# A change to a kernel

A Trainium2 kernel in raw Bass. Each change is traced through the code before it is run; then its result is given, and at the end why.

## The inputs

From the reference program:

~~~python
D_MODEL = 1024
BATCH = 1
SEQ = 1024
DEPTH = 2
DEC_BATCH = 1
DEC_SEQ = 64
PAST_LEN = 128
CHUNK = 64
D_CONV = D_MODEL
CONV_W = 3
RET_HEADS = 4
RET_DK = D_MODEL // 8
RET_DV = D_MODEL // 4
D_QK = RET_HEADS * RET_DK
D_RV = RET_HEADS * RET_DV
IN_SIZES = (D_CONV, D_CONV, D_CONV, D_CONV, D_QK, D_QK, D_RV, D_RV, D_MODEL, D_MODEL)
D_IN = sum(IN_SIZES)
ROPE_BASE = 10000.0
EPS = 1e-6
kernel_name = "gated_shortconv_retention_stream_step"
_drawn_inputs = setup_inputs
def setup_inputs(seed: int = 0) -> dict:
    key = jax.random.key(seed)
    ks = jax.random.split(key, 12)
    f32 = jnp.float32
    x_prompt = jax.random.normal(ks[0], (BATCH, SEQ, D_MODEL), f32)
    x_sample = jax.random.normal(ks[1], (DEC_BATCH, DEC_SEQ, D_MODEL), f32)
    state_conv = jax.random.normal(ks[2], (DEPTH, DEC_BATCH, CONV_W - 1, D_CONV), f32)
    state_ret = 0.5 * jax.random.normal(ks[3], (DEPTH, DEC_BATCH, RET_HEADS, RET_DK, RET_DV), f32)
    norm_g = 1.0 + 0.02 * jax.random.normal(ks[4], (DEPTH, D_MODEL), f32)
    w_in = jax.random.normal(ks[5], (DEPTH, D_MODEL, D_IN), f32) * D_MODEL ** -0.5
    conv_w = jax.random.normal(ks[6], (DEPTH, CONV_W, D_CONV), f32) * CONV_W ** -0.5
    w_a = jax.random.normal(ks[7], (DEPTH, D_CONV, D_MODEL), f32) * D_CONV ** -0.5
    w_r = jax.random.normal(ks[8], (DEPTH, D_RV, D_MODEL), f32) * D_RV ** -0.5
    w_o = jax.random.normal(ks[9], (DEPTH, D_MODEL, D_MODEL), f32) * D_MODEL ** -0.5
    final_g = 1.0 + 0.02 * jax.random.normal(ks[10], (D_MODEL,), f32)
    return {"x_prompt": x_prompt, "x_sample": x_sample, "state_conv": state_conv,
            "state_ret": state_ret, "norm_g": norm_g, "w_in": w_in, "conv_w": conv_w,
            "w_a": w_a, "w_r": w_r, "w_o": w_o, "final_g": final_g}
def setup_inputs(seed=0):
    import zlib
    import numpy as np
    out = dict(_drawn_inputs(seed))
    spreads = {}
    factors = {}
    for name, (base, spread) in spreads.items():
        noise = np.random.default_rng([zlib.crc32(name.encode()), seed]).standard_normal(out[name].shape)
        drawn = base * np.exp(spread * noise) if base else spread * noise
        out[name] = __import__('jax').numpy.asarray(drawn.astype(out[name].dtype))
    for name, factor in factors.items():
        out[name] = (out[name] * factor).astype(out[name].dtype)
    return out
~~~

## The kernel

This version passes the check below. Parts that the changes do not touch are left out, as marked.

~~~python
import concourse.bass as bass
from concourse import mybir
from contextlib import ExitStack
F32 = mybir.dt.float32
F32R = mybir.dt.float32r
BF16 = mybir.dt.bfloat16
ALU = mybir.AluOpType
ACT = mybir.ActivationFunctionType
P = 128
D = 1024
KT = D // P
SEQ, DEC, PAST = 1024, 64, 128
LAYERS = 2
HEADS, DK, DV = 4, 128, 256
CHUNK = 128
NCH = SEQ // CHUNK
SAMP = SEQ
TAIL = SAMP + DEC
COLS = TAIL
U_SAMP = SEQ + 2
BANK = 512
# ... lines 22 to 25 left out
EPS = 1e-6
Y_POOL = (2, 5)
Y_DVE = (0, 1, 3, 4, 6, 7, 8)
HC, B_, C_, ZA, Q_, K_, V_, ZR, GA, GR = 0, 1024, 2048, 3072, 4096, 4608, 5120, 6144, 7168, 8192
# ... lines 30 to 32 left out
NPAR = 96
NG = 4
PAIRS = [(kind, m) for m in range(KT) for kind in "AB"] + [(kind, h) for h in range(HEADS) for kind in "VZK"] \
    + [("G", m) for m in range(NG // 2, KT)]
NP = len(PAIRS)
U_G, U_A, U_R, U_O, NU = 0, NG, NG + 8, NG + 16, NG + 24
# ... lines 39 to 42 left out
def pair_columns(n):
    kind, m = PAIRS[n]
    return {"A": (HC + m * P, C_ + m * P), "B": (B_ + m * P, ZA + m * P), "V": (V_ + m * DV, V_ + m * DV + P),
# ... lines 46 to 74 left out
ACT_OUTS = [NG + sum(len(stores_of(i)) for i in range(n) if PAIRS[i][0] == "G") for n in range(NP + 1)]
def pair_count(l, n):
    return l * ((NP + 1 - n % 2) // 2) + n // 2 + 1
def build(nc, x_prompt, x_sample, state_conv, state_ret, norm_g, w_in, conv_w, w_a, w_r, w_o, final_g,
          rope_c, head_c, ident_c, y_prompt, y_sample, conv_p, ret_p, conv_s, ret_s, x_keep):
    with ExitStack() as ctx:
# ... lines 81 to 85 left out
        def place(name, shape, dtype, offset=None):
            n = 2 if dtype == BF16 else 4
            for s in shape[1:]:
                n *= s
            if offset is None:
                offset = at[0]
                at[0] += (n + 31) // 32 * 32
            return nc.alloc_sbuf_tensor_at(name, shape, dtype, offset=base + offset)
        TILE = COLS * 4
        QUAD = 4 * TILE
        QB12, QB11, QB21, QB22, QT = 0, QUAD, 2 * QUAD, 3 * QUAD, 4 * QUAD
        quad_at = {B11: QB11, B21: QB21, B22: QB22, T1_: QT, T2_: QT + QUAD, T3_: QT + 2 * QUAD, T4_: QT + 3 * QUAD, "B12": QB12}
        t_hi, t_lo, t_raw = {}, {}, {}
        for i, a in quad_at.items():
            t_hi[i] = place(f"t{i}_hi", [P, 4, HALF], F32R, offset=a)
            t_lo[i] = place(f"t{i}_lo", [P, 4, HALF], F32R, offset=a + QUAD // 2)
            if i in (T1_, T2_, T3_, T4_):
                t_raw[i] = place(f"t{i}_raw", [P, 4, HALF], F32, offset=a + QUAD // 2)
# ... lines 104 to 110 stand in the diff
        def split_tiles(name, places):
            return [(place(f"{name}_hi{k}", [P, COLS], F32R, offset=a), place(f"{name}_lo{k}", [P, COLS], F32R, offset=a + TILE),
                     place(f"{name}_raw{k}", [P, COLS], F32, offset=a + TILE)) for k, a in enumerate(places)]
        prod = split_tiles("prod", [QT + k * 2 * TILE for k in range(KT)])
        merged = split_tiles("m", [QT + k * 2 * TILE for k in range(KT)])
        raw_at = at[0]
        at[0] += 4 * P * KT * 4
        ring = at[0]
        at[0] += 7 * 4 * P * 4 * 2
        w_pair = [place(f"w_pair{b}", [P, 2, KT, P], F32, offset=raw_at + b * 2 * P * KT * 4) for b in range(2)]
        w_raw = [place(f"w_raw{s}", [P, D], F32, offset=raw_at + s * D * 4) for s in range(2)]
        s_hi = [place(f"s_hi{j}", [P, 4, P], F32R, offset=ring + j * 4096) for j in range(7)]
        s_lo = [place(f"s_lo{j}", [P, 4, P], F32R, offset=ring + j * 4096 + 2048) for j in range(7)]
        w_hi = [place(f"w_hi{s}", [P, D], F32R, offset=ring + s * 8192) for s in range(2)]
        w_lo = [place(f"w_lo{s}", [P, D], F32R, offset=ring + s * 8192 + 4096) for s in range(2)]
        u_at = at[0]
        U = place("U", [P, COLS + 8], F32)
        X0 = U[:, 2:2 + COLS]
        x1_t = place("X1", [P, COLS], F32)
        X1 = x1_t[:, :]
        XB = (X0, X1)
        par_rows = place("par_rows", [P, P], F32, offset=u_at + 64)
        snaps_at = at[0]
        snap = [place(f"snap{i}", [P, HALF], F32) for i in range(4)]
        acc = place("acc", [P, COLS], F32, offset=snaps_at)
        sq = place("sq", [P, COLS], F32, offset=snaps_at + TILE)
# ... lines 137 to 142 stand in the diff
        sB = place("sB", [P, 4, P], F32)
        hc = place("hc", [P, HEADS, NHC], F32, offset=sums_at)
        junk = [place(f"junk{c}", [P, DV], BF16, offset=sums_at + HEADS * NHC * 4 + c * 512) for c in range(4)]
        at[0] = max(at[0], sums_at + HEADS * NHC * 4 + 2048)
        rs_at = at[0]
        rs = place("rs", [P, COLS], F32)
        decayed = place("decayed", [P, NCH, CHUNK], F32, offset=rs_at)
        ident = place("ident", [P, P], F32)
        ones = place("ones", [P, P], F32)
        par = place("par", [P, NPAR], F32)
        conv_keep = place("conv_keep", [P, 2, 2, KT], F32)
        sums = place("sums", [P, 9], F32)
        means = place("means", [P, 9], F32)
# ... lines 156 to 160 left out
        I = ident[:, :]
# ... lines 162 to 166 left out
        z = [place(f"z{v}", [P, COLS], F32, offset=QB12 + v * TILE) for v in range(2)]
        K_lo = place("K_lo", [P, NCH, DK], F32R, offset=QB12 + 2 * TILE)
        Pr_hi = place("Pr_hi", [P, NCH, CHUNK], F32R, offset=QB12 + 2 * TILE + 4096)
        Pr = place("Pr", [P, NCH + 1, CHUNK], F32, offset=QB12 + 2 * TILE + 4096)
        V_lo = place("V_lo", [P, NCH, DV], F32R, offset=ring + 4 * 4096)
        Pr_lo = place("Pr_lo", [P, NCH, CHUNK], F32R, offset=ring + 6 * 4096)
# ... lines 173 to 177 left out
        V_hi = [place(f"V_hi{b}", [P, NCH, DV], F32R, offset=a) for b, a in enumerate((v0_at, v1_at))]
        V = [place(f"V{b}", [P, NCH + 1, DV], F32, offset=a) for b, a in enumerate((v0_at, v1_at))]
        K_hi = place("K_hi", [P, NCH, DK], F32R, offset=k_at)
        K = place("K", [P, NCH + 1, DK], F32, offset=k_at)
        S = place("S", [P, NCH + 2, DV], F32, offset=s_at)
        S_lo = place("S_lo", [P, NCH - 1, DV], F32R, offset=s_at)
        o = split_tiles("o", [QB22, QB11, QB22 + 2 * TILE, QB11 + 2 * TILE, QB12 + 2 * TILE, ring + 4 * 4096,
                              QB21, QB21 + 2 * TILE])
        a_out = X1
        ps = ctx.enter_context(nc.psum_tensor("ps", [P, 8, BANK], F32))
        psf = ps[:, :, :].rearrange("p b n -> p (b n)")
        def slot(s):
            return ps[:, 3 * s:3 * s + 3, 0:THIRD]
        def region(r):
            return ps[:, r:r + 2, 0:PART]
        def parts(a):
            return a.rearrange("p (c n) -> p c n", n=PART)
        def slot_pieces(s):
            return ((ps[:, 3 * s:3 * s + 2, 0:THIRD], lambda a: a[:, 0:2 * THIRD].rearrange("p (c n) -> p c n", c=2)),
                    (ps[:, 3 * s + 2, 0:LAST], lambda a: a[:, 2 * THIRD:COLS]))
# ... lines 198 to 204 left out
        k_s = ps[0:DEC, 5, 0:DK]
        v_s = ps[0:DEC, 5, DK:DK + DV]
        score_s = ps[0:DEC, 5, DK + DV:DK + DV + DEC]
        kv_s = ps[:, 5, 0:DV]
        out_s = ps[0:DEC, 5, DV:2 * DV]
        o_s = ps[:, 6, 0:2 * DEC].rearrange("p (v n) -> p v n", v=2)
        def sem(name):
            return ctx.enter_context(nc.semaphore(name))
        ident_loaded, consts_loaded, ones_set = sem("ident_loaded"), sem("consts_loaded"), sem("ones_set")
        rows_loaded = [sem(f"rows_loaded{c}") for c in range(NCH + 1)]
        set_once, act_table = sem("set_once"), sem("act_table")
        params_turned, params_ready = sem("params_turned"), sem("params_ready")
        rows_turned, rows_squared = sem("rows_turned"), sem("rows_squared")
        x_cols_act, x_cols_dve = sem("x_cols_act"), sem("x_cols_dve")
# ... lines 219 to 234 left out
        act_high, act_ready = sem("act_high"), sem("act_ready")
# ... lines 236 to 238 left out
        mean_ready, norm_power, diag_ready = sem("mean_ready"), sem("norm_power"), sem("diag_ready")
# ... lines 240 to 263 left out
        def chunk_cols(c):
            return (c * CHUNK, CHUNK) if c < NCH else (SAMP, DEC)
# ... lines 266 to 272 left out
        def _(sp):
# ... lines 274 to 276 left out
            sp.dma_start(x1_t[0:DEC, 0:D], x_sample[0]).then_inc(rows_loaded[NCH], 16)
# ... lines 278 to 287 left out
                sp.dma_start(w_raw[u % 2][:, :].rearrange("p (k n) -> p k n", k=KT), column_tile(w, l, col)).then_inc(raw_loaded[u % 2], 16)
            def prepared(l, n):
                g = l * NP + n
                sp.wait_ge(s_added, 4 * g + 4)
                sp.wait_ge(s_low_dve, 3 * g + 3)
            def load_pair(l, n):
                if n >= 2:
                    prepared(l, n - 2)
                elif n == 0:
                    sp.wait_ge(weights_split, l * NU + U_G + NG)
                for i, col in enumerate(pair_columns(n)):
# ... lines 299 to 304 stand in the diff
                    sp.wait_ge(x_stored[k + 4 * j], 16 * (l + 1))
                    sp.dma_start(xs[b][j][:, :], x_keep[:, k + 4 * j, :]).then_inc(xs_loaded[b], 16)
            def store_pair(l, n):
                for i, (what, m, b) in enumerate(stores_of(n)):
                    if what in ("ga", "gr"):
                        sp.wait_ge(out_act, l * ACT_OUTS[NP] + ACT_OUTS[n] + i + 1)
                    else:
                        sp.wait_ge(out_dve, l * DVE_OUTS[NP] + DVE_OUTS[n] + i + 1)
                    sp.dma_start(kept[what][m], E[b][:, :]).then_inc(e_stored[b], 16)
            def load_kv(l, h):
                kept_there(sp, "k", l, h)
# ... lines 316 to 333 left out
            def gate_there(what, l, m):
                if m < NG // 2:
                    sp.wait_ge(g0_stored[what == "gr"], 16 * (NG // 2 * l + m + 1))
# ... lines 337 to 348 left out
            def load_merge(l, m):
                if m == 0:
                    sp.wait_ge(a_gated, l * KT + KT)
                elif m == 1:
# ... lines 353 to 363 left out
            def load_x(l, m):
                sp.wait_ge(x_stored[m], 16 * (l + 1))
                if l < LAYERS - 1:
                    if m < 2:
                        sp.wait_ge(merged_sum, l * KT + KT - 1 + m)
                    else:
                        sp.wait_ge(x_stored[m - 2], 16 * (l + 2))
                        sp.wait_ge(act_ready, (l + 1) * KT + m - 1)
# ... lines 372 to 384 left out
            for l in range(LAYERS):
# ... lines 386 to 393 left out
                for idx in range(2, NG):
# ... lines 395 to 400 left out
                for i in range(2, NG):
                    store_gate(l, i)
                for n in range(NP):
                    if n + 2 < NP:
                        load_pair(l, n + 2)
                    elif n + 2 == NP:
# ... lines 407 to 474 left out
                if l == LAYERS - 1:
# ... lines 476 to 479 left out
                    sp.dma_start(X1[:, 0:D], final_g.rearrange("(a n) -> a n", a=1).to_broadcast([P, D])).then_inc(g_loaded, 16)
# ... lines 481 to 483 left out
                for m in range(KT):
                    if m + 2 < KT:
                        load_unit(l, U_O + m + 2)
                    elif l < LAYERS - 1:
# ... lines 488 to 493 left out
            for c in (0, 1, 3, 4, 2, 6, 7, 5, 8):
# ... lines 495 to 500 left out
                else:
                    sp.dma_start(y_sample[0], y_rows[0:DEC, c, :]).then_inc(y_stored, 16)
# ... lines 503 to 506 left out
        def _(pool):
# ... lines 508 to 512 left out
            def split(l, idx):
# ... lines 514 to 518 left out
                elif u >= 2:
                    pool.wait_ge(unit_done, u - 1)
                tt(w_hi[s][:, :], w_raw[s][:, :], zero[:, 0:1].to_broadcast([P, D]), ALU.add).then_inc(weights_hi, 1)
                pool.wait_ge(weights_hi, u + 1)
                tt(w_lo[s][:, :], w_raw[s][:, :], w_hi[s][:, :].bitcast(F32), ALU.subtract).then_inc(weights_split, 1)
            def quadrant(l, n, i, k):
                return w_pair[n % 2][:, i, 4 * k:4 * k + 4, :]
            def low(l, n, j, src):
                g = l * NP + n
                pool.wait_ge(s_high, 7 * g + j + 1)
                tt(s_lo[j][:, :, :], src, s_hi[j][:, :, :].bitcast(F32), ALU.subtract).then_inc(s_low_pool, 1)
            def prepare_first(l, n):
# ... lines 531 to 536 left out
                tt(sA[:, :, :], quadrant(l, n, 1, 0), quadrant(l, n, 1, 1), ALU.add).then_inc(s_added, 1)
# ... lines 538 to 550 left out
            def norm_rstd(k):
                pool.wait_ge(mean_ready, k + 1)
                tt(power[:, :], means[:, :], neg_half[:, :], ALU.pow).then_inc(norm_power, 1)
            def o_pow(n, part, rows, c0, count):
                pool.wait_ge(o_mean, 3 * n + part + 1)
                tt(power[0:rows, c0:c0 + count], means[0:rows, c0:c0 + count],
                   neg_half[0:rows, c0:c0 + count], ALU.pow).then_inc(o_power, 1)
            for l in range(LAYERS):
# ... lines 559 to 565 left out
                for idx in range(2, NG):
# ... lines 567 to 572 left out
                for h in range(HEADS):
                    hn = l * HEADS + h
                    split(l, U_A + 2 * h + 2)
                    o_pow(hn, 0, DEC, 8, 1)
# ... lines 577 to 583 left out
            norm_rstd(LAYERS)
            pool.wait_ge(g_loaded, 16)
            for i, c in enumerate(Y_POOL):
                pool.wait_ge(y_scaled, i + 1)
                tt(y_rows[:, c, :], y_rows[:, c, :], X1[:, 0:D], ALU.mult).then_inc(y_gained, 1)
        @block.scalar
        def _(act):
            act.dma_start(par_rows[PG:PG + 16, :], norm_g.rearrange("l (k p) -> (l k) p", p=P)).then_inc(consts_loaded, 16)
            act.dma_start(par_rows[PW:PW + 48, :], conv_w.rearrange("l w (k p) -> (l w k) p", p=P)).then_inc(consts_loaded, 16)
            act.dma_start(par_rows[PS:PS + 32, :], state_conv.rearrange("l b r (k p) -> (l b r k) p", p=P)).then_inc(consts_loaded, 16)
# ... lines 594 to 610 stand in the diff
            def high_h(l, k, src):
                scale = par[:, PG + l * KT + k:PG + l * KT + k + 1]
                for half, i in enumerate((B11, "B12") if k < 4 else (B21, B22)):
                    do(t_hi[i][:, k % 4, :], src[:, half * HALF:(half + 1) * HALF], ACT.Copy, scale=scale).then_inc(act_high, 1)
            def copy_rstd(k):
                act.wait_ge(rstd_spread, k + 1)
                do(rs[:, 0:SEQ], psf[:, 4 * BANK:4 * BANK + SEQ], ACT.Copy).then_inc(rstd_copied, 1)
                do(rs[:, SEQ:COLS], ps[:, 7, 0:DEC], ACT.Copy).then_inc(rstd_copied, 1)
            def scale_xs(l, k):
                b = 1 - k % 2
                act.wait_ge(xs_loaded[b], 32 * (2 * l + k // 2 + 1))
                m = PG + l * KT + k
                do(xs[b][0][:, :], xs[b][0][:, :], ACT.Copy, scale=par[:, m:m + 1]).then_inc(xs_scaled, 1)
            def high_t(l, k):
                for i, order in ((T1_, 1), (T3_, 2), (T2_, 3), (T4_, 4)):
                    act.wait_ge(t_added, 16 * l + 4 * k + order)
                    do(t_hi[i][:, k, :], t_raw[i][:, k, :], ACT.Copy).then_inc(t_high, 1)
            def gate_first(l, i):
                act.wait_ge(g_scaled, 16 * l + i + 1)
                do(XB[i % 2], XB[i % 2], ACT.Sigmoid).then_inc(out_act, 1)
            def high_w(l, n, j):
                g = l * NP + n
                src = {M1: (0, 0), M2: (0, 1), M4: (1, 1)}.get(j)
                if n == 0:
                    if j < 4:
                        act.wait_ge(unit_done, l * NU + (U_G + NG - 1 if j < 2 else U_G + NG))
# ... lines 637 to 640 left out
                if src is not None:
                    act.wait_ge(pair_loaded[n % 2], 32 * pair_count(l, n))
                    a = w_pair[n % 2][:, src[0], 4 * src[1]:4 * src[1] + 4, :]
# ... lines 644 to 646 left out
                do(s_hi[j][:, :, :], a, ACT.Copy).then_inc(s_high, 1)
            def take(l, n, i):
# ... lines 649 to 654 left out
                do(parts(snap[i][:, :]), region((0, 4, 0, 0)[i]), ACT.Copy).then_inc(snapped, 1)
            def swap(l, n, j):
# ... lines 657 to 659 left out
                do(E[2 + j][0:64, :], E[j][64:128, :], ACT.Copy).then_inc(swapped, 1)
                do(E[2 + j][64:128, :], E[j][0:64, :], ACT.Copy).then_inc(swapped, 1)
            def finish(l, n):
                kind, m = PAIRS[n]
                t = l * KT + m
                if kind == "A":
                    act.wait_ge(u_ready, t + 1)
                    own = par[:, PW + l * 24 + 16 + m:PW + l * 24 + 16 + m + 1]
                    do(X1[:, 0:SEQ], U[:, 2:2 + SEQ], ACT.Identity, scale=own)
                    do(X1[:, SAMP:TAIL], U[:, 2 + U_SAMP:2 + U_SAMP + DEC], ACT.Identity, scale=own).then_inc(conv_first, 1)
                elif kind == "B":
                    act.wait_ge(za_scaled, t + 1)
                    do(E[1][:, :], E[3][:, :], ACT.Sigmoid).then_inc(za_gate, 1)
                elif kind == "Z":
                    for j in range(2):
                        act.wait_ge(z_scaled, 2 * (l * HEADS + m) + j + 1)
                        do(XB[1 - j], E[2 + j][:, :], ACT.Sigmoid).then_inc(z_gate, 1)
                elif kind == "K":
                    swap(l, n, 1)
                elif kind == "G":
                    for j, b in enumerate(pair_buffers(n)):
                        act.wait_ge(g_scaled, 16 * l + 2 * m + j + 1)
                        do(E[b][:, :], E[b][:, :], ACT.Sigmoid).then_inc(out_act, 1)
            def high_prod(l, k):
                act.wait_ge(prod_loaded[k], 16 * (l + 1))
                do(prod[k][0][:, :], prod[k][2][:, :], ACT.Copy).then_inc(prod_high, 1)
            def take_a(l, m):
# ... lines 687 to 692 left out
                for psum, cols in slot_pieces(0):
                    i = do(cols(a_out), psum, ACT.Copy)
                i.then_inc(a_taken, 1)
            def squares(n, part, rows, c0, srcs):
                act.wait_ge(o_squared, 3 * n + part)
                for j, src in enumerate(srcs):
                    i = do(junk[j][0:rows, :], src, ACT.Square, accum_out=sums[0:rows, c0 + j:c0 + j + 1])
                i.then_inc(o_squared, 1)
            def high_q(l, h):
                act.wait_ge(q_loaded, 16 * (l * HEADS + h + 1))
                act.wait_ge(b_done, (l * HEADS + h) * NB)
                do(q_hi[:, :], qT[:, 0:SEQ], ACT.Copy).then_inc(q_high, 1)
            def high_state(hn, part):
                a, b = ((0, 3), (3, NCH - 1))[part]
                act.wait_ge(scanned, hn * NCH + b + 1)
                do(S_hi[:, a:b, :], S[:, a:b, :], ACT.Copy).then_inc(s_state_high, 1)
            def high_o(l, k):
                act.wait_ge(o_loaded[k], 16 * (l + 1))
                do(o[k][0][:, :], o[k][2][:, :], ACT.Copy).then_inc(o_high, 1)
            def high_m(l, m):
                act.wait_ge(merged_sum, l * KT + m + 1)
                do(merged[m][0][:, :], gate_in[m % 2][:, :], ACT.Copy).then_inc(m_high, 1)
            for l in range(LAYERS):
# ... lines 716 to 723 stand in the diff
                high_t(l, 1)
                gate_first(l, 1)
                scale_xs(l, 2)
                high_t(l, 2)
                scale_xs(l, 3)
                high_t(l, 3)
                high_w(l, 0, M1)
                high_w(l, 0, M2)
                for i in range(2, NG - 1):
                    gate_first(l, i)
                for j in (M5, M6, M3, M7, M4):
                    high_w(l, 0, j)
                for i in range(max(2, NG - 1), NG):
# ... lines 737 to 768 left out
                for h in range(HEADS):
# ... lines 770 to 775 left out
                    do(K_hi[:, :, :], by_chunk(sm_a), ACT.Identity, scale=hc[:, h, KDEC:KDEC + 1]).then_inc(k_high, 1)
# ... lines 777 to 780 left out
                    do(V_hi[h % 2][:, :, 0:P], by_chunk(sm_a), ACT.Copy).then_inc(v_high, 1)
# ... lines 782 to 787 left out
                    do(Pr_hi[:, :, :], decayed[:, :, :], ACT.Copy).then_inc(pr_high, 1)
                    act.wait_ge(b_done, hn * NB + S_V1 + 1)
                    do(V_hi[h % 2][:, :, P:DV], by_chunk(sm_b), ACT.Copy).then_inc(v_high, 1)
                    act.wait_ge(c_done, hn * NC_ + C_X + 1)
                    do(K[0:DEC, NCH, :], k_s, ACT.Identity, scale=hc[0:DEC, h, KDECS:KDECS + 1])
                    do(V[h % 2][0:DEC, NCH, :], v_s, ACT.Copy).then_inc(sample_copied, 1)
# ... lines 794 to 796 left out
                    squares(hn, 0, DEC, 8, [out_s])
# ... lines 798 to 808 left out
                for v in range(2):
                    do(o[6 + v][0][:, :], z[v][:, :], ACT.Copy).then_inc(o_high, 1)
                for m in range(KT):
                    high_m(l, m)
                for m in range(KT):
                    act.wait_ge(o_taken, l * KT + m + 1)
                    src = XB[m % 2] if l < LAYERS - 1 else x_end[:, m, :]
                    if l < LAYERS - 1:
                        high_h(l + 1, m, src)
                    if m == 0:
                        act.wait_ge(m_ready, l * KT + KT)
                        do(acc[:, :], src, ACT.Square).then_inc(squared, 1)
                    elif m < KT - 1:
                        act.wait_ge(ssq_added, l * (KT - 1) + m - 1)
                        do(sq[:, :], src, ACT.Square).then_inc(squared, 1)
            act.wait_ge(norm_power, LAYERS + 1)
            for c in Y_POOL:
                act.wait_ge(y_turned, c + 1)
                a = 2 * BANK * (c % 3)
                do(y_rows[:, c, :], psf[:, a:a + D], ACT.Copy, scale=power[:, c:c + 1]).then_inc(y_scaled, 1)
        @block.vector
        def _(dve):
            V_ = nc.vector
            tt, stt = V_.tensor_tensor, V_.scalar_tensor_tensor
            wrote = [0]
            def done(i):
                i.then_inc(dve_wrote, 1)
                wrote[0] += 1
                return wrote[0]
            def after(n):
                dve.wait_ge(dve_wrote, n)
            V_.memset(means[:, :], 1.0).then_inc(set_once, 1)
            for c in (1, 3, 5, 7, NCH):
                dve.wait_ge(rows_turned, c + 1)
# ... lines 843 to 852 stand in the diff
            dve.wait_ge(x_cols_dve, 5)
            def low_h(l, k, src):
                scale = par[:, PG + l * KT + k:PG + l * KT + k + 1]
                for half, i in enumerate((B11, "B12") if k < 4 else (B21, B22)):
                    dve.wait_ge(act_high, 2 * (l * KT + k) + half + 1)
                    r = stt(t_lo[i][:, k % 4, :], src[:, half * HALF:(half + 1) * HALF], scale,
                            t_hi[i][:, k % 4, :].bitcast(F32), ALU.mult, ALU.subtract)
                r.then_inc(act_ready, 1)
            def norm_means(l):
                dve.wait_ge(norm_summed, l + 1)
                V_.tensor_scalar(means[:, 0:NCH], ps[:, 3, 0:NCH], 1.0 / D, EPS, ALU.mult, ALU.add)
                d = done(V_.tensor_scalar(means[0:DEC, 8:9], ps[0:DEC, 3, 8:9], 1.0 / D, EPS, ALU.mult, ALU.add))
                after(d)
                stt(means[:, 0:NCH], ps[:, 3, 16:16 + NCH], 1.0 / D, means[:, 0:NCH], ALU.mult, ALU.add)
                stt(means[0:DEC, 8:9], ps[0:DEC, 3, 24:25], 1.0 / D, means[0:DEC, 8:9], ALU.mult, ALU.add).then_inc(mean_ready, 1)
            def norm_diag(k):
                dve.wait_ge(norm_power, k + 1)
                if k:
                    dve.wait_ge(x_stored[KT - 2], 16 * (k + 1))
                tt(X0[:, 0:SEQ].rearrange("p (c n) -> p c n", n=P), I[:, None, :].to_broadcast([P, NCH, P]),
                   power[:, 0:NCH, None].to_broadcast([P, NCH, P]), ALU.mult)
                V_.tensor_scalar(X0[0:DEC, SAMP:TAIL], I[0:DEC, 0:DEC], power[0:DEC, 8:9], None, ALU.mult).then_inc(diag_ready, 1)
            def combine_t(l, k):
                a, b = xs[1 - k % 2]
                gain = par[:, PG + l * KT + k + 4:PG + l * KT + k + 5]
                dve.wait_ge(xs_scaled, 4 * l + k + 1)
                t1, t2, t3, t4 = (t_raw[i][:, k, :] for i in (T1_, T2_, T3_, T4_))
                b11, b12, x21, x22 = a[:, 0:HALF], a[:, HALF:COLS], b[:, 0:HALF], b[:, HALF:COLS]
                tt(t1, b12, b11, ALU.subtract).then_inc(t_added, 1)
                stt(t3, x22, gain, b12, ALU.mult, ALU.subtract).then_inc(t_added, 1)
                dve.wait_ge(t_added, 16 * l + 4 * k + 1)
                stt(t2, x22, gain, t1, ALU.mult, ALU.subtract).then_inc(t_added, 1)
                dve.wait_ge(t_added, 16 * l + 4 * k + 3)
                stt(t4, x21, gain, t2, ALU.mult, ALU.subtract).then_inc(t_added, 1)
            def low_t(l, k):
                dve.wait_ge(t_added, 16 * l + 4 * k + 4)
                for order, i in enumerate((T1_, T3_, T2_, T4_)):
                    dve.wait_ge(t_high, 16 * l + 4 * k + order + 1)
                    r = tt(t_lo[i][:, k, :], t_raw[i][:, k, :], t_hi[i][:, k, :].bitcast(F32), ALU.subtract)
                r.then_inc(t_ready, 1)
            def gate_first(l, i):
# ... lines 894 to 896 left out
                if i >= 2:
                    dve.wait_ge(g0_stored[j], 16 * (NG // 2 * l + i // 2))
                elif j == 1 and l:
                    dve.wait_ge(x_stored[KT - 1], 16 * (l + 1))
                b0, b3 = G_BANKS[j][0], G_BANKS[j][3]
                tt(parts(XB[j][:, 0:3 * PART]), ps[:, b0:b0 + 3, 0:PART], parts(rs[:, 0:3 * PART]), ALU.mult)
                i = tt(XB[j][:, 3 * PART:COLS], ps[:, b3, 0:PART], rs[:, 3 * PART:COLS], ALU.mult)
                i.then_inc(g_scaled, 1)
            def low_w(l, n, j):
                g = l * NP + n
                dve.wait_ge(s_high, 7 * g + j + 1)
                src = w_pair[n % 2][:, 1, 4:8, :] if j == M4 else (sA if j == M3 else sB)[:, :, :]
                tt(s_lo[j][:, :, :], src, s_hi[j][:, :, :].bitcast(F32), ALU.subtract).then_inc(s_low_dve, 1)
            def combine(l, n, q):
# ... lines 911 to 918 left out
                tt(parts(out), psum, kept_part, ALU.add).then_inc(combined, 1)
            def tap(w, back):
                for out, u, n in ((0, 2, SEQ), (SAMP, 2 + U_SAMP, DEC)):
                    i = stt(X1[:, out:out + n], U[:, u - back:u - back + n], par[:, w:w + 1], X1[:, out:out + n], ALU.mult, ALU.add)
                return i
            def conv_input(l, n):
# ... lines 925 to 929 left out
                if m == 0:
                    for j in range(2):
                        dve.wait_ge(g0_stored[j], 16 * NG // 2 * (l + 1))
                    dve.wait_ge(conv_stored, 64 * l)
                    dve.wait_ge(set_once, 2)
                after(d)
                tt(U[:, 2:2 + SEQ], E[0][:, 0:SEQ], E[1][:, 0:SEQ], ALU.mult)
                d = done(tt(U[:, 2 + U_SAMP:2 + U_SAMP + DEC], E[0][:, SAMP:TAIL], E[1][:, SAMP:TAIL], ALU.mult))
                after(d)
                V_.tensor_copy(conv_keep[:, 0, :, m], U[:, SEQ:2 + SEQ])
                V_.tensor_copy(conv_keep[:, 1, :, m], U[:, U_SAMP + DEC:2 + U_SAMP + DEC]).then_inc(conv_kept, 1)
                s = PS + l * 16 + m
                V_.tensor_copy(U[:, 2 + SEQ:3 + SEQ], par[:, s:s + 1])
                V_.tensor_copy(U[:, 3 + SEQ:4 + SEQ], par[:, s + 8:s + 9]).then_inc(u_ready, 1)
# ... lines 944 to 950 left out
            def finish(l, n):
# ... lines 952 to 962 left out
                elif kind == "V":
                    for b in range(2):
                        tt(E[b][:, :], E[b][:, :], rs[:, :], ALU.mult).then_inc(out_dve, 1)
                elif kind == "Z":
# ... lines 967 to 972 left out
                elif kind == "K":
# ... lines 974 to 977 left out
                    for j in range(2):
# ... lines 979 to 983 left out
                        tt(E[2 + j][:, :], E[j][:, :], E[2 + j][:, :], ALU.add).then_inc(out_dve, 1)
                elif kind == "G":
# ... lines 986 to 995 left out
            def mean(hn, part, rows, c0, count):
                h = hn % HEADS
                dve.wait_ge(o_squared, 3 * hn + part + 1)
                V_.tensor_scalar(means[0:rows, c0:c0 + count], sums[0:rows, c0:c0 + count], hc[0:rows, h, OA_:OA_ + 1],
                                 EPS, ALU.mult, ALU.add).then_inc(o_mean, 1)
            def normalise(hn, part, rows, c0, count, src):
                h = hn % HEADS
                dve.wait_ge(o_power, 3 * hn + part + 1)
                d = done(V_.tensor_scalar(rstds[0:rows, c0:c0 + count], power[0:rows, c0:c0 + count], hc[0:rows, h, OB_:OB_ + 1],
                                          None, ALU.mult))
                after(d)
                i = tt(V[h % 2][0:rows, c0:c0 + count, :], src, rstds[0:rows, c0:c0 + count, None].to_broadcast([rows, count, DV]), ALU.mult)
                i.then_inc((c_free, a_free, b_free)[part], 1)
# ... lines 1009 to 1019 left out
            def scan(l, h, c):
                small = by_value((sm_a, sm_b)[c // 4])
                if c == 0:
                    i = V_.tensor_copy(S[:, 0, :], small[:, 0, :])
                else:
                    i = stt(S[:, c, :], S[:, c - 1, :], hc[:, h, G128:G128 + 1], small[:, c % 4, :], ALU.mult, ALU.add)
                return i
            def low_state(hn, part):
                a, b = ((0, 3), (3, NCH - 1))[part]
                dve.wait_ge(s_state_high, 2 * hn + part + 1)
                tt(S_lo[:, a:b, :], S[:, a:b, :], S_hi[:, a:b, :].bitcast(F32), ALU.subtract).then_inc(s_state_split, 1)
            def low_o(l, k, src):
                dve.wait_ge(o_high, l * KT + k + 1)
                tt(o[k][1][:, :], src, o[k][0][:, :].bitcast(F32), ALU.subtract).then_inc(o_ready, 1)
            for l in range(LAYERS):
# ... lines 1035 to 1049 stand in the diff
                for i in range(2, NG):
                    gate_first(l, i)
                for j in (M3, M7, M4):
                    low_w(l, 0, j)
                for n in range(NP):
                    more = n + 1 < NP
                    if n and PAIRS[n - 1][0] == "A":
                        conv_input(l, n - 1)
                        combine(l, n, 0)
                        taps_done[0] = conv_taps(l, n - 1)
                    else:
# ... lines 1061 to 1073 left out
                for h in range(HEADS):
# ... lines 1075 to 1104 left out
                    tt(Pr[0:DEC, NCH, 0:DEC], score_s, hc[0:DEC, h, MASK:MASK + DEC], ALU.mult).then_inc(c_free, 1)
# ... lines 1106 to 1120 left out
                    stt(S[:, NCH, :], S[:, NCH + 1, :], hc[:, h, G64:G64 + 1], kv_s, ALU.mult, ALU.add).then_inc(sample_state, 1)
                    mean(hn, 0, DEC, 8, 1)
                    normalise(hn, 0, DEC, 8, 1, out_s[:, None, :])
# ... lines 1124 to 1136 left out
                for m in range(KT):
# ... lines 1138 to 1144 left out
                    tt(gate_in[m % 2][:, :], gate_in[m % 2][:, :], XB[m % 2], ALU.add).then_inc(merged_sum, 1)
                    dve.wait_ge(m_high, l * KT + m + 1)
                    tt(merged[m][1][:, :], gate_in[m % 2][:, :], merged[m][0][:, :].bitcast(F32), ALU.subtract).then_inc(m_ready, 1)
                for m in range(KT):
# ... lines 1149 to 1151 left out
                    for psum, cols in slot_pieces(m % 2):
                        i = tt(cols(xm), psum, cols(xm), ALU.add)
# ... lines 1154 to 1161 left out
                    if 0 < m < KT - 1:
# ... lines 1163 to 1165 left out
                        tt(acc[:, :], acc[:, :], sq[:, :], ALU.add).then_inc(ssq_added, 1)
                norm_means(l)
            dve.wait_ge(norm_power, LAYERS + 1)
            dve.wait_ge(g_loaded, 16)
            for c in Y_DVE:
                dve.wait_ge(y_turned, c + 1)
                n = P if c < NCH else DEC
                a = 2 * BANK * (c % 3)
                stt(y_rows[0:n, c, :], psf[0:n, a:a + D], power[0:n, c:c + 1], X1[0:n, 0:D], ALU.mult, ALU.mult).then_inc(y_read, 1)
        @block.tensor
# ... lines 1176 to 1181 stand in the diff
                    pe.wait_ge((x_cols_act, x_cols_dve)[c % 2], c // 2)
                _, n = chunk_cols(c)
                src = x_rows[:, c, :] if c < NCH else X1[0:DEC, 0:D]
                for k in range(KT):
# ... lines 1186 to 1193 stand in the diff
                pe.wait_ge(o_taken, KT * (l + 1))
                for t, squares in enumerate((acc, sq)):
                    pe.wait_ge(ssq_added, l * (KT - 1) + KT - 2 + t)
                    for c in range(NCH + 1):
                        a, n = chunk_cols(c)
                        i = mm(ps[0:n, 3, 16 * t + c:16 * t + c + 1], squares[:, a:a + n], ones[:, 0:1], start=True, stop=True)
                i.then_inc(norm_summed, 1)
            def norm_spread(l):
                pe.wait_ge(diag_ready, l + 1)
                for c in range(NCH):
                    mm(psf[:, 4 * BANK + c * P:4 * BANK + (c + 1) * P], ones[:, :], X0[:, c * P:(c + 1) * P], start=True, stop=True)
                mm(ps[:, 7, 0:DEC], ones[0:DEC, :], X0[0:DEC, SAMP:TAIL], start=True, stop=True).then_inc(rstd_spread, 1)
            def gate_unit(l, i_):
                j, u = i_ % 2, l * NU + U_G + i_
                pe.wait_ge(weights_split, u + 1)
                if i_ == 0 and l:
                    pe.wait_ge(o_taken, KT * (l - 1) + KT - 1)
                if i_ == 1:
                    pe.wait_ge(rstd_copied, 2 * (l + 1))
                if i_ >= 2:
# ... lines 1214 to 1224 stand in the diff
                                   src[:, k % 4, (blk % 2) * PART:(blk % 2 + 1) * PART],
                                   start=(k == 0 and t == 0), stop=(k == KT - 1 and t == 2))
                i.then_inc(unit_done, 1)
            def product(l, n, j):
                r, operand = REGION[j], (B11, B21, T1_, T2_, B22, T3_, T4_)[j]
                for k in range(4):
                    for t, (s, b) in enumerate(((s_hi, t_hi), (s_hi, t_lo), (s_lo, t_hi))):
                        for p in range(2):
                            i = mm(ps[:, r + p, 0:PART], s[j][:, k, :], b[operand][:, k, p * PART:(p + 1) * PART],
                                   start=(FRESH[j] and k == 0 and t == 0), stop=(k == 3 and t == 2),
                                   skip_group_check=True)
                i.then_inc(product_done, 1)
            def pair(l, n):
                g = l * NP + n
                if n == 0:
                    pe.wait_ge(g_scaled, 16 * l + NG - 1)
# ... lines 1241 to 1245 left out
                if n == 0:
                    pe.wait_ge(g_scaled, 16 * l + NG)
# ... lines 1248 to 1265 left out
            def row_tile(u, slot_, k, tiles):
                hi, lo = tiles[k][0], tiles[k][1]
                for t, (w, b) in enumerate(((w_hi, hi), (w_hi, lo), (w_lo, hi))):
                    for c, cn in enumerate((THIRD, THIRD, LAST)):
                        i = mm(ps[:, 3 * slot_ + c, 0:cn], w[u % 2][:, k * P:(k + 1) * P], b[:, c * THIRD:c * THIRD + cn],
# ... lines 1271 to 1277 left out
            def turn_keys(l, h):
# ... lines 1279 to 1283 left out
                for c in range(NCH):
                    i = turn(by_chunk(sm_a)[:, c, :], kT[:, c * CHUNK:(c + 1) * CHUNK], I)
                i.then_inc(a_done, 1)
            def turn_values(l, h, v):
# ... lines 1288 to 1293 left out
                for c in range(NCH):
                    i = turn(out[:, c, :], vT[v][:, c * CHUNK:(c + 1) * CHUNK], I)
# ... lines 1296 to 1304 left out
            def sample_batch(l, h):
                pe.wait_ge(c_free, 2 * (l * HEADS + h))
                mm(score_s, kT[:, SAMP:TAIL], qT[:, SAMP:TAIL], start=True, stop=True)
                turn(k_s, kT[:, SAMP:TAIL], I)
                for v in range(2):
                    i = turn(v_s[:, v * P:(v + 1) * P], vT[v][:, SAMP:TAIL], I)
# ... lines 1311 to 1319 left out
            def sample_output(l, h):
# ... lines 1321 to 1323 left out
                mm(kv_s, K[0:DEC, NCH, :], V[h % 2][0:DEC, NCH, :], start=True, stop=True)
                mm(out_s, Pr[0:DEC, NCH, 0:DEC], V[h % 2][0:DEC, NCH, :], start=True, stop=False)
# ... lines 1326 to 1341 left out
            def turn_output_sample(hn):
                pe.wait_ge(b_free, 5 * hn + 2)
                pe.wait_ge(a_free, 3 * hn + 3)
                pe.wait_ge(c_free, 2 * hn + 2)
                for v in range(2):
                    i = mm(o_s[:, v, :], V[hn % 2][0:DEC, NCH, v * P:(v + 1) * P], I[0:DEC, 0:DEC], start=True, stop=True)
                i.then_inc(b_done, 1)
            def turn_output(hn, v):
                pe.wait_ge(b_free, 5 * hn + 3 + v)
                for c in range(NCH):
                    i = turn(by_chunk(sm_b)[:, c, :], V[hn % 2][:, c, v * P:(v + 1) * P], I)
# ... lines 1353 to 1361 stand in the diff
                for h in range(HEADS):
                    hn = l * HEADS + h
                    for step in range(2 * KT):
                        m, k = 2 * h + step // KT, step % KT
                        u = l * NU + U_A + m
                        if step == 0:
                            turn_keys(l, h)
                        elif step == 3:
                            turn_values(l, h, 0)
                        elif step == 5 and h:
                            turn_output_sample(hn - 1)
                            turn_output(hn - 1, 0)
                        elif step == 7 and h:
                            turn_output(hn - 1, 1)
                        elif step == 8:
                            scores(l, h)
                        elif step == 9:
                            turn_values(l, h, 1)
                            sample_batch(l, h)
                        elif step == 11:
                            keys_by_values(l, h, 0)
                        elif step == 12:
                            keys_by_values(l, h, 1)
                        elif step == 14:
                            sample_output(l, h)
                        elif step == 15:
# ... lines 1388 to 1434 left out
            pe.wait_ge(mean_ready, LAYERS + 1)
            for c in range(NCH + 1):
                if c - 3 in Y_POOL:
                    pe.wait_ge(y_scaled, Y_POOL.index(c - 3) + 1)
                elif c >= 3:
                    pe.wait_ge(y_read, Y_DVE.index(c - 3) + 1)
                a, n = chunk_cols(c)
                for k in range(KT):
                    o_ = 2 * BANK * (c % 3) + k * P
                    i = turn(psf[0:n, o_:o_ + P], x_end[:, k, a:a + n], I)
                i.then_inc(y_turned, 1)
_INS = ["x_prompt", "x_sample", "state_conv", "state_ret", "norm_g", "w_in", "conv_w", "w_a", "w_r", "w_o", "final_g"]
_OUTS = [(1, SEQ, D), (1, DEC, D), (LAYERS, 1, 2, D), (LAYERS, 1, HEADS, DK, DV),
         (LAYERS, 1, 2, D), (LAYERS, 1, HEADS, DK, DV)]
def shape_constants(np):
# ... lines 1450 to 1452 left out
    pos[SAMP:TAIL] = PAST + np.arange(DEC)
# ... lines 1454 to 1461 left out
    for h in range(HEADS):
# ... lines 1463 to 1465 left out
        heads[h, 0:DEC, KDECS] = g ** (DEC - 1 - i[0:DEC])
# ... lines 1467 to 1469 left out
        heads[h, :, G64] = g ** DEC
    return {"rope_c": rope, "head_c": heads, "ident_c": np.eye(P, dtype=np.float32)}
def kernel(**inputs):
# ... lines 1473 to 1485 left out
    for i, shape in enumerate(_OUTS):
# ... lines 1487 to 1491 left out
~~~

## The check

Each version is built for the chip and then run in the instruction-level simulator with its race detector on. The run must end, and the outputs must be finite and agree with the reference within bounds. A version can fail by a data race, a semaphore race, a deadlock, NaN or inf, wrong values, a read of memory that it has not written, or a refusal by the build. The simulator fills memory that was never written with NaN and refuses most reads of bytes that still belong to an earlier tile.

## Change 1, to the kernel above

~~~diff
--- before.py
+++ after.py
@@ -104,7 +104,6 @@
         at[0] = 8 * QUAD
         x_rows = place("x_rows", [P, NCH, D], F32, offset=QT)
         x = place("x", [P, KT, COLS], F32, offset=QT + 2 * QUAD)
-        row_squares = place("row_squares", [P, NCH + 1, D], BF16, offset=QB12)
         x_end = place("x_end", [P, KT, COLS], F32, offset=0)
         y_rows = place("y_rows", [P, NCH + 1, D], F32, offset=KT * TILE)
         E = [place(f"e{b}", [P, COLS], F32, offset=QB12 + b * TILE) for b in range(4)]
@@ -137,6 +136,8 @@
         xs = [[place(f"xs{b}{j}", [P, COLS], F32, offset=a + j * TILE) for j in range(2)]
               for b, a in enumerate((snaps_at, ring + 4 * 4096))]
         gate_in = [place(f"a_in{j}", [P, COLS], F32, offset=snaps_at + j * TILE) for j in range(2)]
+        row_squares = [place(f"row_squares{c}", [P, D], BF16, offset=snaps_at + c * 2048 if c < 4 else ring + 4 * 4096 + (c - 4) * 2048)
+                       for c in range(NCH + 1)]
         S_hi = place("S_hi", [P, NCH - 1, DV], F32R, offset=snaps_at)
         sums_at = at[0]
         sA = place("sA", [P, 4, P], F32)
@@ -299,6 +300,8 @@
                     sp.dma_start(w_pair[n % 2][:, i, :, :], column_tile(w_in, l, col)).then_inc(pair_loaded[n % 2], 16)
             def load_xs(l, k):
                 b = 1 - k % 2
+                if l == 0 and k == 0:
+                    sp.wait_ge(rows_squared, NCH + 1)
                 if k >= 2:
                     sp.wait_ge(t_added, 4 * (4 * l + k - 1))
                 for j in range(2):
@@ -594,17 +597,19 @@
             act.wait_ge(ones_set, 3)
             do = nc.scalar.activation
             do(junk[3][:, 0:1], zero[:, :], ACT.Sigmoid).then_inc(act_table, 1)
-            for c in range(NCH + 1):
+            act.wait_ge(params_turned, 1)
+            do(par[:, :], ps[:, 6, 0:NPAR], ACT.Copy).then_inc(params_ready, 1)
+            def square_rows(c):
                 act.wait_ge(rows_loaded[c], 16)
                 _, n = chunk_cols(c)
                 src = x_rows[:, c, :] if c < NCH else X1[0:DEC, 0:D]
-                do(row_squares[0:n, c, :], src, ACT.Square, accum_out=sums[0:n, c:c + 1]).then_inc(rows_squared, 1)
-                if c % 2 == 0 and c < NCH:
+                do(row_squares[c][0:n, :], src, ACT.Square, accum_out=sums[0:n, c:c + 1]).then_inc(rows_squared, 1)
+            for c in range(NCH - 1):
+                square_rows(c)
+                if c % 2 == 0:
                     act.wait_ge(rows_turned, c + 1)
                     a, n = chunk_cols(c)
                     do(x[:, :, a:a + n], psf[:, 0:KT * n].rearrange("p (k n) -> p k n", k=KT), ACT.Copy).then_inc(x_cols_act, 1)
-            act.wait_ge(params_turned, 1)
-            do(par[:, :], ps[:, 6, 0:NPAR], ACT.Copy).then_inc(params_ready, 1)
             act.wait_ge(params_ready, 1)
             act.wait_ge(x_cols_act, 4)
             act.wait_ge(x_cols_dve, 5)
@@ -716,8 +721,13 @@
                 if l == 0:
                     for k in range(KT):
                         high_h(0, k, x[:, k, :])
+                        if k in (1, 3):
+                            square_rows(NCH - 1 + k // 2)
+                else:
+                    scale_xs(l, 0)
                 copy_rstd(l)
-                scale_xs(l, 0)
+                if l == 0:
+                    scale_xs(l, 0)
                 scale_xs(l, 1)
                 high_t(l, 0)
                 gate_first(l, 0)
@@ -843,10 +853,11 @@
                 a, n = chunk_cols(c)
                 b = 3 * BANK * (c % 2)
                 V_.tensor_copy(x[:, :, a:a + n], psf[:, b:b + KT * n].rearrange("p (k n) -> p k n", k=KT)).then_inc(x_cols_dve, 1)
-            dve.wait_ge(rows_squared, NCH + 1)
-            dve.wait_ge(set_once, 1)
-            V_.tensor_scalar(means[:, 0:NCH], sums[:, 0:NCH], 1.0 / D, EPS, ALU.mult, ALU.add)
-            V_.tensor_scalar(means[0:DEC, 8:9], sums[0:DEC, 8:9], 1.0 / D, EPS, ALU.mult, ALU.add).then_inc(mean_ready, 1)
+            def row_means():
+                dve.wait_ge(rows_squared, NCH + 1)
+                dve.wait_ge(set_once, 1)
+                V_.tensor_scalar(means[:, 0:NCH], sums[:, 0:NCH], 1.0 / D, EPS, ALU.mult, ALU.add)
+                V_.tensor_scalar(means[0:DEC, 8:9], sums[0:DEC, 8:9], 1.0 / D, EPS, ALU.mult, ALU.add).then_inc(mean_ready, 1)
             dve.wait_ge(params_ready, 1)
             V_.memset(U[:, 0:2], 0.0).then_inc(set_once, 1)
             dve.wait_ge(x_cols_act, 4)
@@ -1035,15 +1046,21 @@
                 if l == 0:
                     for k in range(KT):
                         low_h(0, k, x[:, k, :])
-                norm_diag(l)
-                if l == 0:
+                        if k == 2:
+                            row_means()
+                        elif k == 4:
+                            norm_diag(0)
                     for k in range(KT):
                         dve.wait_ge(x_stored[k], 16)
                     dve.wait_ge(act_ready, KT)
+                    combine_t(l, 0)
                 else:
                     dve.wait_ge(unit_done, l * NU)
+                    combine_t(l, 0)
+                    norm_diag(l)
                 for k in range(4):
-                    combine_t(l, k)
+                    if k:
+                        combine_t(l, k)
                     low_t(l, k)
                     if k < 2:
                         gate_first(l, k)
@@ -1176,6 +1193,8 @@
         def _(pe):
             mm, turn = nc.tensor.matmul, nc.tensor.transpose
             pe.wait_ge(ident_loaded, 16)
+            pe.wait_ge(consts_loaded, 48)
+            turn(ps[:, 6, 0:NPAR], par_rows[0:NPAR, :], I[0:NPAR, 0:NPAR]).then_inc(params_turned, 1)
             for c in range(NCH + 1):
                 pe.wait_ge(rows_loaded[c], 16)
                 if c >= 2:
@@ -1186,8 +1205,6 @@
                     a = 3 * BANK * (c % 2) + k * n
                     i = turn(psf[:, a:a + n], src[:, k * P:(k + 1) * P], I[0:n, 0:n])
                 i.then_inc(rows_turned, 1)
-            pe.wait_ge(consts_loaded, 48)
-            turn(ps[:, 6, 0:NPAR], par_rows[0:NPAR, :], I[0:NPAR, 0:NPAR]).then_inc(params_turned, 1)
             pe.wait_ge(ones_set, 3)
             pe.wait_ge(params_ready, 1)
             def norm_sums(l):
@@ -1214,11 +1231,15 @@
                     pe.wait_ge(g_scaled, 16 * l + i_ - 1)
                 for k in range(KT):
                     if i_ == 0:
-                        pe.wait_ge(act_ready, l * KT + k + 1)
+                        pe.wait_ge(act_high, 2 * (l * KT + k + 1))
                     if i_ == 0 and l and k == 3:
                         norm_sums(l - 1)
+                    if i_ == 0 and k == (7 if l else 6):
+                        norm_spread(l)
                     left, right = (B11, "B12") if k < 4 else (B21, B22)
-                    for t, (w, part) in enumerate(((w_hi, t_hi), (w_hi, t_lo), (w_lo, t_hi))):
+                    for t, (w, part) in enumerate(((w_hi, t_hi), (w_lo, t_hi), (w_hi, t_lo))):
+                        if i_ == 0 and t == 2:
+                            pe.wait_ge(act_ready, l * KT + k + 1)
                         for blk in range(4):
                             src = part[(left, right)[blk // 2]]
                             i = mm(ps[:, G_BANKS[j][blk], 0:PART], w[u % 2][:, k * P:(k + 1) * P],
@@ -1353,9 +1374,7 @@
                 i.then_inc(b_done, 1)
             for l in range(LAYERS):
                 last = l * NP + NP - 1
-                gate_unit(l, 0)
-                norm_spread(l)
-                for i_ in range(1, NG):
+                for i_ in range(NG):
                     gate_unit(l, i_)
                 for n in range(NP):
                     pair(l, n)
~~~

### Trace

1. The diff, hunk by hunk.
 - `row_squares` leaves QB12 and becomes nine BF16 tiles, c<4 at `snaps_at`, the rest at `ring + 4 * 4096`.
 - `load_xs(0,0)` gains a wait of `rows_squared` for 9.
 - ACT copies `par` first, squares rows 0..6, and defers rows 7 and 8.
 - ACT squares 7 and 8 after `high_h` k=1 and k=3. In layer 1 `scale_xs(l,0)` goes ahead of `copy_rstd`.
 - DVE's means become `row_means`.
 - DVE calls it after `low_h` k=2 and calls `norm_diag(0)` after k=4. In layer 1 `combine_t(l,0)` precedes `norm_diag`.
 - PE turns the parameters first (bank 6).
 - `gate_unit` 0 waits `act_high`, then `act_ready` before t=2. Terms 1 and 2 are swapped, and `norm_spread` moves inside at k=6 or 7.
 - The PE main loop loses its separate `norm_spread`.

2. Space for `row_squares`. A tile is 1024*2 = 2048 bytes. c=0..3 covers `snaps_at`+0..8192, and `acc` plus `sq` span 2*4352 = 8704 there. c=4..8 covers ring+16384..26624, and the ring is 7*4096 = 28672. `w_hi`/`w_lo` end at ring+16384, so Pool's early splits do not touch it. `at[0]` does not grow.

3. Does a later writer hit those bytes early? `load_xs(0,0)` fills xs[1] at ring+16384; `load_xs(0,1)` fills xs[0] at `snaps_at`. The former holds SP until `rows_squared` is 9, and a later call on SP inherits that. The call order is in left-out lines, but k=0 before k=1 is how ACT consumes them. `s_hi[4..6]` are written by ACT itself, after `xs_scaled` work that depends on these loads. `row_squares` is never read. Closed for the printed order.

4. Sources of the deferred squares. `square_rows(7)` reads x_rows[:,7,:] at QT+28672..32768, which T1/T2 overlay (2*QUAD = 34816). The first writer there is `combine_t(0,0)`, on DVE after `row_means`, which waited for 9. `square_rows(8)` reads X1[0:64]; `gate_first(0,1)` writes X1 later on the same DVE queue. Both are ordered.

5. ACT's `par` copy first: can it hang? ACT issues the three constant DMAs ahead of its waits; PE waits 48, turns 96 rows (16+48+32 filled), and increments `params_turned`. None of these needs a row. PE's row loop uses banks 0,1 and 3,4, not 6. `par_rows` lies in U from u_at+64; DVE's memset of U[:,0:2] covers u_at..+8 and follows `params_ready`. `x_cols_act` still comes from c=0,2,4,6, which makes 4, and rows 7 and 8 are turned by PE and copied by DVE without ACT. No cycle.

6. Layer 0 waits. DVE: low_h 0..2, then 9 squares. ACT reaches square 8 after `high_h(0,3)`, which waits on no DVE result after `x_cols_dve` 5. `mean_ready` 1 releases Pool's `norm_rstd(0)`, then `norm_power` 1, then `norm_diag(0)` after low_h k=4, then PE at k=6. PE needs `act_high` 14 there, which ACT supplies alone. `set_once` >= 1 is now waited after the second memset was issued; both increments come from the in-order DVE queue, so 1 still implies the first.

7. Is Pool able to reach `norm_rstd(0)` before unit 0 ends? `split` of u=2 waits `unit_done` u-1, and unit 0 now contains `norm_spread`. If `norm_rstd` stood after split 2, it would hang. Pool's `for idx in range(2, NG)` follows left-out lines 559 to 565, and nothing printed places `norm_rstd` later; the deciding lines are left out, so no fault is shown.

8. Banks for `norm_spread` inside the unit. It writes banks 4,5,7. Could that clobber the open group? Unit 0's result had to survive `norm_spread` before, since `gate_first` multiplies it by `rs` afterwards. It also survives `norm_sums` in bank 3. `G_BANKS[0]` thus avoids 3,4,5,7. The Trainium skill says a first matmul clears bits only in its own bank and quadrants, so the open sums keep theirs. `gate_unit` 1 still waits `rstd_copied`. ACT's copy of 4,5,7 meets PE only in other banks.

9. Does `rstd_copied` no longer implying unit 0 complete matter? `gate_first` reads unit banks; its opening lines 894 to 896 are left out. The same function serves i=1..3, whose units come after the spread, so it must wait on `unit_done` generically. No gap is visible.

10. Matmul terms. t=0 is (w_hi, t_hi) with start at k=0, t=1 (w_lo, t_hi), t=2 (w_hi, t_lo) with stop at k=7. `act_high` rises by 2 per k, so 2*(8l+k+1) means both halves are written; `t_lo` follows `act_ready`. `w_lo` is covered by `weights_split`. The sum is the same.

11. Layer 1 cycle test. DVE: `unit_done` 28, `combine_t(1,0)` needs `xs_scaled` 5, from ACT's `scale_xs(1,0)`, now before `copy_rstd(1)`. That needs xs_loaded[1], which SP issues after `x_stored` 32 on tiles 0 and 4. Then `norm_diag(1)` gives `diag_ready` 2, PE at k=7 spreads, ACT copies, and `low_t(1,0)` waits on `high_t` behind it. `mean_ready` 2 comes from `norm_means(0)`, already run on DVE, fed by `norm_sums` at k=3, before k=7. `t_raw` overlays `merged`, and `unit_done` 28 still precedes the write. The circle is open, provided SP's load is not behind unit 0's completion (left out).

12. X0 reuse: `norm_diag(1)` keeps `x_stored[6]` and its place after `norm_power` 2, hence after `norm_sums` and the ACT reads of X0 that fed `sq`. `gate_first(1,0)` overwrites X0 after the spread has been copied.

13. Weighing. No printed line shows an unordered access, a wrong index or a cycle. The riskiest new access is the xs load over `row_squares` bytes, closed by `sp.wait_ge(rows_squared, NCH + 1)`; what remains uncertain is the unseen Pool and SP order around `norm_rstd` and `load_xs`. The forecast is a pass, with a hang as the nearest alternative.

Verdict before the run: it passes the check (chance of passing: 82 in 100).

### Result

The version passed the check. It also gave the right result on a Trainium2 chip.

## Why change 1 passed

A near version failed with a data race:

~~~text
RaceCondition: Single-core race (core 0)
WRITE(row_squares_71) without proper synchronization with prior op WRITE(t0_hi_49) which is Activation instruction #17, but this WRITE is only synchronized with Activation instructions through #16.
Prior Instruction I-3000 : ACT Activation wait:S[x_cols_dve]>=5 out=[dt.float32r@t0_hi_49_set:[[2176, 128], [1, 544]]] in=[dt.float32@x_70_set:[[8704, 128], [1, 544]], 0, dt.float32@par_175_set:[[96, 128], [1, 1]], 0] func=ActivationFunctionType.Copy  update:S[act_high]++1
[cut]
~~~

From that version to this one:

~~~diff
--- before.py
+++ after.py
@@ -105,5 +105,4 @@
         x_rows = place("x_rows", [P, NCH, D], F32, offset=QT)
         x = place("x", [P, KT, COLS], F32, offset=QT + 2 * QUAD)
-        row_squares = place("row_squares", [P, NCH + 1, D], BF16, offset=QB12)
         x_end = place("x_end", [P, KT, COLS], F32, offset=0)
         y_rows = place("y_rows", [P, NCH + 1, D], F32, offset=KT * TILE)
@@ -138,4 +137,6 @@
               for b, a in enumerate((snaps_at, ring + 4 * 4096))]
         gate_in = [place(f"a_in{j}", [P, COLS], F32, offset=snaps_at + j * TILE) for j in range(2)]
+        row_squares = [place(f"row_squares{c}", [P, D], BF16, offset=snaps_at + c * 2048 if c < 4 else ring + 4 * 4096 + (c - 4) * 2048)
+                       for c in range(NCH + 1)]
         S_hi = place("S_hi", [P, NCH - 1, DV], F32R, offset=snaps_at)
         sums_at = at[0]
@@ -300,4 +301,6 @@
             def load_xs(l, k):
                 b = 1 - k % 2
+                if l == 0 and k == 0:
+                    sp.wait_ge(rows_squared, NCH + 1)
                 if k >= 2:
                     sp.wait_ge(t_added, 4 * (4 * l + k - 1))
@@ -601,5 +604,5 @@
                 _, n = chunk_cols(c)
                 src = x_rows[:, c, :] if c < NCH else X1[0:DEC, 0:D]
-                do(row_squares[0:n, c, :], src, ACT.Square, accum_out=sums[0:n, c:c + 1]).then_inc(rows_squared, 1)
+                do(row_squares[c][0:n, :], src, ACT.Square, accum_out=sums[0:n, c:c + 1]).then_inc(rows_squared, 1)
             for c in range(NCH - 1):
                 square_rows(c)
~~~

The riskiest point is the scratch of the deferred squares. `square_rows(7)` and `square_rows(8)` now run after `high_h` for k=1 and k=3, when `t_hi` already holds data.

In the near version `row_squares` was `[P, NCH + 1, D]` BF16 at `QB12`: 9*2048 = 18432 bytes, against QUAD = 17408. Row 8 covers bytes 16384..18432, so its last 1024 lie on the first slice of the tile at `QB11`, the `t0_hi` of the message (written by I-3000 with `act_high`). The message does not name the row; row 8 is likely, since no other row reaches 17408. Between that write and the square ACT waits for nothing that covers it, and the junk would also replace values that the matmuls read; that loss is by the code, not run to a result.

In the earlier passing kernel all squares preceded `high_h`, and `act.wait_ge(params_ready, 1)` on a copy issued after them stood between.

Here the rows sit at `snaps_at` and `ring + 4 * 4096`. Their next writers in layer 0 are the `xs` loads, held by `sp.wait_ge(rows_squared, NCH + 1)`, except for the last 1536 bytes of row 8: these lie past the end of `xs[1]` and are next written through `s_hi[6]`, by ACT after its waits for those loads. The deciding rule comes from the message: an ACT write over another write's bytes must be synchronized with it. The place of the bytes comes from the code.

The trace in hindsight. The decision rests on steps 2 and 3: where the new squares lie and the SP wait that holds the `xs` loads. The trace did not ask why `QB12` had to be left.

Step 4 is false in "The first writer there is `combine_t(0,0)`": T2's raw tile starts at QT+26112, and its k=0 slice ends at QT+28288, below row 7 at QT+28672, so `combine_t(0,1)` is the first. The order still holds, since it is later on the same DVE queue.

Steps 3, 7, 8, 9 and 11 rest partly on left-out lines: SP's call order, the place of `norm_rstd`, `G_BANKS`, and the opening of `gate_first`. The pass settles the doubts about a hang in steps 7 and 11.

To carry over. When scratch writes are moved later past the first writes of tiles that overlay them, compute the scratch's full byte span, including what spills into the next region, and find the wait that orders each overlapping writer.
